# A change to a kernel

A Trainium2 kernel in Tile for eight cores. Each change is traced through the code before it is run; then its result is given, and at the end why.

## The inputs

From the reference program:

~~~python
D_MODEL = 1024
BATCH = 1
SEQ = 1024
DEPTH = 1
CTX_LEN = 256
GRID_W = 64
POOL_WIDTH = D_MODEL
POOL_GROUPS = 4
POOL_GROUP_DIM = POOL_WIDTH // POOL_GROUPS
POOL_WINDOWS = (2, 4, 8, 16)
N_HEADS = 16
QK_NOPE = 128
QK_ROPE = 64
V_DIM = 128
Q_LORA = 256
KV_LORA = 128
MLA_WIDTH = N_HEADS * V_DIM
ROPE_THETA = 10000.0
Q_BLOCK = 128
NORM_EPS = 1e-6
IN_SPLITS = (POOL_WIDTH, POOL_WIDTH, Q_LORA, KV_LORA + QK_ROPE, MLA_WIDTH, D_MODEL, D_MODEL)
IN_WIDTH = sum(IN_SPLITS)
kernel_name = "hybrid_pool_mla_prefix_dit_block"
_drawn_inputs = setup_float32
def setup_float32(seed: int = 0) -> dict:
    key = jax.random.key(0)
    ks = jax.random.split(key, 20)
    f32 = jnp.float32
    n = lambda k, shape, s: jax.random.normal(k, shape, f32) * s
    return {
        "x": n(ks[0], (BATCH, SEQ, D_MODEL), 1.0),
        "c": n(ks[1], (BATCH, D_MODEL), 1.0),
        "ctx": n(ks[2], (BATCH, CTX_LEN, D_MODEL), 1.0),
        "c_ctx": n(ks[3], (D_MODEL,), 1.0),
        "ada_w": n(ks[4], (DEPTH, D_MODEL, 3 * D_MODEL), D_MODEL ** -0.5),
        "ada_b": n(ks[5], (DEPTH, 3 * D_MODEL), 0.02),
        "norm_g": 1.0 + n(ks[6], (DEPTH, D_MODEL), 0.05),
        "w_in": n(ks[7], (DEPTH, D_MODEL, IN_WIDTH), D_MODEL ** -0.5),
        "b_gate": n(ks[8], (DEPTH, 2 * D_MODEL), 0.02),
        "w_pool": n(ks[9], (DEPTH, POOL_GROUPS, POOL_GROUP_DIM, POOL_GROUP_DIM), POOL_GROUP_DIM ** -0.5),
        "pool_scale": 1.0 + n(ks[10], (DEPTH, POOL_WIDTH), 0.1),
        "q_norm_g": 1.0 + n(ks[11], (DEPTH, Q_LORA), 0.05),
        "w_qb": n(ks[12], (DEPTH, Q_LORA, N_HEADS * (QK_NOPE + QK_ROPE)), Q_LORA ** -0.5),
        "kv_norm_g": 1.0 + n(ks[13], (DEPTH, KV_LORA), 0.05),
        "w_kvb": n(ks[14], (DEPTH, KV_LORA, N_HEADS * (QK_NOPE + V_DIM)), KV_LORA ** -0.5),
        "w_proj_pool": n(ks[15], (DEPTH, POOL_WIDTH, D_MODEL), POOL_WIDTH ** -0.5),
        "w_proj_mla": n(ks[16], (DEPTH, MLA_WIDTH, D_MODEL), MLA_WIDTH ** -0.5),
        "w_out": n(ks[17], (DEPTH, D_MODEL, D_MODEL), D_MODEL ** -0.5),
        "final_g": 1.0 + n(ks[18], (D_MODEL,), 0.05),
    }
def setup_float32(seed=0):
    import zlib
    import numpy as np
    out = dict(_drawn_inputs(seed))
    spreads = {}
    factors = {'ctx': 8.0,
     'ada_b': 4.093,
     'norm_g': 2.679,
     'b_gate': 8.0,
     'q_norm_g': 8.0,
     'kv_norm_g': 8.0}
    for name, (base, spread) in spreads.items():
        noise = np.random.default_rng([zlib.crc32(name.encode()), seed]).standard_normal(out[name].shape)
        drawn = base * np.exp(spread * noise) if base else spread * noise
        out[name] = __import__('jax').numpy.asarray(drawn.astype(out[name].dtype))
    for name, factor in factors.items():
        out[name] = (out[name] * factor).astype(out[name].dtype)
    return out
def setup_inputs():
    return {k: jnp.asarray(v).astype(jnp.bfloat16) for k, v in setup_float32(0).items()}
~~~

## The kernel

This version passes the check below. Parts that the changes do not touch are left out, as marked.

~~~python
import contextlib
import numpy as np
from concourse import mybir
import concourse.bass as bass
from concourse.libnrt import PhysicalAddress
from concourse.masks import make_identity
from concourse.replica_groups import get_dma_mask_from_physical, logical_to_physical_core_id
F32 = mybir.dt.float32
BF = mybir.dt.bfloat16
F16 = mybir.dt.float16
AF = mybir.ActivationFunctionType
ALU = mybir.AluOpType
AX = mybir.AxisListType
GROUPS = [list(range(8))]
SYNC = (mybir.DependencyClass.Sync, mybir.DependencyReason.DATA)
def input_shard_spec():
    cores = ("core_a", "core_b", "hbm")
    return {
        "ctx": (None, cores, None),
        "ada_w": (None, None, cores),
        "ada_b": (None, cores),
    }
def _tables():
    grid_w, half = 64, 32
    t_row = np.repeat(np.arange(16, dtype=np.float32), grid_w)
    t_col = np.tile(np.arange(grid_w, dtype=np.float32), 16)
# ... lines 27 to 31 left out
    tab = np.zeros((8, 128, 1040), np.float16)
# ... lines 33 to 55 left out
def kernel(tc, ins, outs):
    with contextlib.ExitStack() as es:
        E = mybir.EngineType
        es.enter_context(tc.manual_schedule(engines={E.PE, E.DVE, E.Activation, E.SP, E.Pool}))
        _body(tc, ins, outs, es)
def _body(tc, ins, outs, es):
# ... lines 62 to 64 left out
    w_in = ins["w_in"][0].rearrange("(k p) c -> p k c", p=128)
# ... lines 66 to 70 left out
    psr = es.enter_context(tc.psum_pool(name="psr", bufs=1))
    es0 = contextlib.ExitStack()
    ps0 = es0.enter_context(tc.psum_pool(name="ps0", bufs=5))
    def s_tile(shape, dt, name):
        return ps0.tile(shape, dt, name=name, tag="s")
    vec = sb.tile([16, 128], BF, name="vec")
    vec1 = sb.tile([11, 128], BF, name="vec1")
    vec2 = sb.tile([11, 128], BF, name="vec2")
    def rows(ap):
        return ap.rearrange("(k p) -> k p", p=128)
# ... lines 81 to 84 left out
    ada = wp.tile([128, 8, 384], BF, name="ada", tag="wch")
# ... lines 86 to 88 left out
    xh = sb.tile([48, 1024], BF, name="xh")
    pid = nc.sync.partition_id()
    xo = sb.tile([128, 1024], BF, name="xo")
# ... lines 92 to 96 left out
    wqkv = wp.tile([128, 8, 448], BF, name="wqkv", tag="wch")
    nc.sync.dma_start(out=wqkv[:, 0:4, :], in_=w_in[:, 0:4, 2048:2496])
    nc.sync.dma_start(out=wqkv[:, 4:6, :], in_=w_in[:, 4:6, 2048:2496])
    ones_b = sb.tile([128, 128], BF, name="ones_b")
    nc.vector.memset(ones_b[:], 1.0)
    def po_alloc(shape, dt, name):
        return psr.tile(shape, dt, name=name, tag="po")
    def sm_alloc(shape, dt, name):
        return psr.tile(shape, dt, name=name, tag="sm")
    def dummies(n):
        pdm = psr.tile([128, 128], F32, name="pdm", tag="f")
        for _ in range(n):
            nc.tensor.matmul(pdm[:], lhsT=ones_b[:], rhs=ones_b[:], start=True, stop=True, skip_group_check=True)
    dummies(26)
    idb = sb.tile([128, 128], BF, name="idb")
    make_identity(nc, idb[:])
    mhalf = sb.tile([128, 4], F32, name="mhalf")
    nc.gpsimd.memset(mhalf[:], -0.5)
    warm = sb.tile([128, 1], F32, name="warm")
    nc.scalar.activation(warm[:], mhalf[:, 0:1], AF.Tanh)
    idh = sb.tile([128, 128], F16, name="idh")
    nc.vector.tensor_copy(idh[:], idb[:])
    st = sb.tile([128, 8], F32, name="st")
    nc.vector.memset(st[:], 1.0)
    s3 = sb.tile([128, 4], F32, name="s3")
    nc.vector.memset(s3[:], 1.0)
    ones_h = sb.tile([128, 128], F16, name="ones_h")
# ... lines 124 to 127 left out
    qrp = sb.tile([128, 16, 128], F16, name="qrp")
    cka = sb.tile([128, 10, 129], F16, name="cka")
    nc.gpsimd.memset(qrp[:], 0.0)
    nc.gpsimd.memset(cka[:, :, 128:129], 1.0)
    krx = sb.tile([128, 8, 128], F16, name="krx")
    nc.vector.memset(krx[64:128], 0.0)
    def rsqrt(dst, src, eps=1e-6):
        nc.gpsimd.tensor_scalar(src, src, eps, None, ALU.add)
        nc.gpsimd.tensor_tensor(dst, src, mhalf[:, 0:1], ALU.pow)
    pv = s_tile([128, 16], BF, "pv")
    nc.tensor.transpose(pv[:], vec[:], idb[0:16, 0:16])
    vc = sb.tile([128, 16], F32, name="vc")
    nc.vector.tensor_copy(vc[:], pv[:])
    th = sb.tile([128, 16], F32, name="th")
    nc.scalar.activation(th[:], vc[:], AF.Tanh, scale=0.5)
    nc.vector.tensor_scalar(th[:], th[:], 0.5, 0.5, ALU.mult, ALU.add)
    sc = sb.tile([128, 2, 8], F16, name="sc")
# ... lines 145 to 148 left out
    vc1 = sb.tile([128, 11], F32, name="vc1")
# ... lines 150 to 157 left out
    adm = sb.tile([128, 3, 2], F32, name="adm")
    junk = sb.tile([128, 1024], BF, name="junk")
    junk2 = sb.tile([128, 1024], BF, name="junk2")
# ... lines 161 to 164 left out
    vc2 = sb.tile([128, 11], F32, name="vc2")
    ps_half = sb.tile([128, 8], F32, name="ps_half")
    nc.scalar.activation(junk[:, 512:1024], xo[:, 512:1024], AF.Square, scale=1.0 / 32, accum_out=st[:, 0:1])
    adg = sb.tile([128, 8, 6], F32, name="adg")
    with tc.collective(replica_groups=GROUPS, shared_outs=[adg[:]], sems=1) as cc:
# ... lines 170 to 177 left out
        nc.gpsimd.tensor_tensor(st[:, 3:4], st[:, 1:2], mhalf[:, 0:1], ALU.pow)
        cc.wait_inc(cc.sems[0], inc, acquire=[adg[:]])
    av = adg[:].rearrange("p r (i w) -> p (r i) w", w=2)
    dgh = sb.tile([48, 48], F16, name="dgh")
    dgx = sb.tile([128, 128], F16, name="dgx")
    nc.vector.tensor_scalar(dgx[:], idh[:], st[:, 2:3], None, ALU.mult)
    AB = sb.tile([128, 2, 8, 2], F32, name="AB")
# ... lines 185 to 193 left out
    def held(dma, src):
        tc.add_manual_dep(dma.ins, src.ins.name, mybir.DependencyInfo(*SYNC), reason="exchange goes first")
    held(nc.sync.dma_start(out=wqkv[:, 6:8, :], in_=w_in[:, 6:8, 2048:2496]), adm_i)
    tab = sb.tile([128, 1040], F16, name="tab")
    tab_src = d_tab[bass.ds(pid, 1)].rearrange("r p t -> (r p) t")
    nc.sync.dma_start(out=tab[:, 0:512], in_=tab_src[:, 0:512])
    wqbt, wkvt = [], []
    for g in range(4):
        t = sb.tile([128, 2, 768], BF, name=f"wqb{g}")
        wqbt.append(t)
        t = sb.tile([128, 1024], BF, name=f"wkv{g}")
        wkvt.append(t)
    def load_g0():
        nc.sync.dma_start(out=wqbt[0][:], in_=w_qb[:, :, 0:768])
        nc.sync.dma_start(out=wkvt[0][:], in_=ins["w_kvb"][0][:, 0:1024])
    def load_g(g, after=None):
        d1 = nc.sync.dma_start(out=wqbt[g][:], in_=w_qb[:, :, g * 768:(g + 1) * 768])
        d2 = nc.sync.dma_start(out=wkvt[g][:], in_=ins["w_kvb"][0][:, g * 1024:(g + 1) * 1024])
        if after is not None:
            held(d1, after)
    W = {}
    def load_w(nm, col, k0, dst=None, between=None):
        t = dst if dst is not None else wp.tile([128, 8, 512], BF, name="wch", tag="wch")
        src = ins[nm][0].rearrange("(k p) c -> p k c", p=128)[:, k0:k0 + 8, col:col + 512]
        for hh in range(2):
            nc.sync.dma_start(out=t[:, hh * 4:(hh + 1) * 4, :], in_=src[:, hh * 4:(hh + 1) * 4, :])
            if hh == 0 and between is not None:
                between()
        W[(nm, col, k0)] = t
    load_w("w_in", 2496, 0, between=load_g0)
    qan = sb.tile([128, 256], F16, name="qan")
    qaT = sb.tile([128, 2, 128], F16, name="qaT")
    qnT = sb.tile([128, 16, 128], F16, name="qnT", tag="A")
    qtT = sb.tile([128, 16, 128], F16, name="qtT")
    wkT = sb.tile([128, 16, 128], BF, name="wkT", tag="G")
    wqr = sb.tile([128, 2, 16, 64], BF, name="wqr", tag="B")
    qraw = sb.tile([128, 8, 128], F16, name="qraw", tag="D")
    rtmp = sb.tile([128, 8, 128], F16, name="rtmp", tag="E")
    ctmp = sb.tile([128, 8, 128], F16, name="ctmp", tag="F")
    bg = sb.tile([16, 128], BF, name="bg")
    bgT = sb.tile([128, 16], F32, name="bgT")
    rot_t = tab[:, 384:512]
    def q0(g, j0=0, j1=4):
        hs = slice(g * 4 + j0, g * 4 + j1)
        for k in range(2):
            nc.gpsimd.tensor_copy(wqr[:, k, hs], wqbt[g][:, k, j0 * 192:j1 * 192].rearrange("p (h c) -> p h c", c=192)[:, :, 128:192])
    def qA(g, alloc, copy, js=range(4)):
        n = len(js)
        pw = alloc([128, n, 128], BF, "pw")
        for i, j in enumerate(js):
            nc.tensor.transpose(pw[:, i, :], wkvt[g][:, j * 256:j * 256 + 128], idb[:])
        copy(wkT[:, g * 4 + js[0]:g * 4 + js[0] + n, :], pw[:])
    scratch, scratch_rd, deferred = [], [], []
    def qB(g, alloc, copy, js=range(4)):
        pn = alloc([128, len(js), 128], F32, "pn")
        for n, j in enumerate(js):
            for k in range(2):
                m = nc.tensor.matmul(pn[:, n, :], lhsT=wqbt[g][:, k, j * 192:j * 192 + 128], rhs=qaT[:, k, :],
                                 start=(k == 0), stop=(k == 1))
                scratch.append(m.ins)
        scratch_rd.append(copy(qnT[:, g * 4 + js[0]:g * 4 + js[-1] + 1, :], pn[:]))
    def qC(g, alloc, copy, js=range(2)):
        pr = alloc([128, len(js), 128], F32, "pr")
        for n, j in enumerate(js):
            for k in range(2):
                m = nc.tensor.matmul(pr[:, n, :], lhsT=wqr[:, k, g * 4 + 2 * j:g * 4 + 2 * j + 2, :].rearrange("p a c -> p (a c)"),
                                 rhs=qaT[:, k, :], start=(k == 0), stop=(k == 1))
                scratch.append(m.ins)
        scratch_rd.append(copy(qraw[:, g * 2 + js[0]:g * 2 + js[-1] + 1, :], pr[:]))
    def gscale(o, i):
        nc.scalar.activation(o, i, AF.Copy, scale=vc2[:, 2:3])
    def gscaled(o, i):
        deferred.append(lambda: gscale(o, i))
    def qD(g, alloc, copy, js=range(4)):
        pt = alloc([128, len(js), 128], F32, "pt")
        for n, j in enumerate(js):
            h = g * 4 + j
            nc.tensor.matmul(pt[:, n, :], lhsT=wkT[:, h, :], rhs=qnT[:, h, :], start=True, stop=True)
        copy(qtT[:, g * 4 + js[0]:g * 4 + js[-1] + 1, :], pt[:])
    def qE(g, alloc, act, js=range(2), defer=None):
        n = len(js)
        gs = slice(g * 2 + js[0], g * 2 + js[-1] + 1)
        prr = alloc([128, n, 128], F32, "prr")
        nc.tensor.matmul(prr[:], lhsT=rot_t, rhs=qraw[:, gs, :], start=True, stop=True)
        cosb = tab[:, 128:256].unsqueeze(1).to_broadcast([128, n, 128])
        sinb = tab[:, 256:384].unsqueeze(1).to_broadcast([128, n, 128])
        eng = nc.gpsimd if act else nc.vector
        eng.tensor_tensor(ctmp[:, gs, :], qraw[:, gs, :], cosb, ALU.mult)
        def fin_rope():
            if act:
                nc.scalar.copy(rtmp[:, gs, :], prr[:])
                eng.tensor_tensor(rtmp[:, gs, :], rtmp[:, gs, :], sinb, ALU.mult)
            else:
                eng.tensor_tensor(rtmp[:, gs, :], prr[:], sinb, ALU.mult)
            qv = qrp[:].rearrange("p (a two) t -> p a two t", two=2)
            eng.tensor_tensor(qv[0:64, gs, 0, :], ctmp[0:64, gs, :], rtmp[0:64, gs, :], ALU.add)
            eng.tensor_tensor(qv[0:64, gs, 1, :], ctmp[64:128, gs, :], rtmp[64:128, gs, :], ALU.add)
        if defer is None:
            fin_rope()
        else:
            defer.append(fin_rope)
    kx = sb.tile([128, 8, 128], F16, name="kx")
    kcr = sb.tile([128, 8, 64], F16, name="kcr")
    with tc.collective(replica_groups=GROUPS, shared_outs=[krx[:], kx[:], kcr[:], cka[:]], sems=4) as cc:
        gh = sb.tile([128, 8], F16, name="gh")
        nc.gpsimd.tensor_scalar(gh[:], av[:, 16:24, 0], 0.5, None, ALU.mult)
        hx = sb.tile([128, 8, 176], F16, name="hx")
        tmpc = sb.tile([128, 8, 48], F32, name="tmpc")
        pay = sb.tile([128, 256], F16, name="pay")
        payc = sb.tile([32, 256], F16, name="payc")
        nc.vector.tensor_scalar(dgh[:], idh[0:48, 0:48], st[0:48, 3:4], None, ALU.mult)
        pxh = s_tile([128, 8, 48], F32, "pxh")
        for k in range(8):
            nc.tensor.matmul(pxh[:, k, :], lhsT=xh[:, k * 128:(k + 1) * 128], rhs=dgh[:], start=True, stop=True)
        for k in range(4):
            nc.vector.tensor_scalar(hx[:, k, 8:136], pxo[k], AB[:, 0, k, 0:1], AB[:, 1, k, 0:1], ALU.mult, ALU.add)
        nc.vector.tensor_tensor(tmpc[:, :, 0:32], pxh[:, :, 0:32], AB[:, 0, :, 1:2].to_broadcast([128, 8, 32]), ALU.mult)
        nc.vector.tensor_tensor(hx[:, :, 144:176], tmpc[:, :, 0:32], AB[:, 1, :, 1:2].to_broadcast([128, 8, 32]), ALU.add)
        for k in range(4, 8):
            nc.scalar.activation(hx[:, k, 8:136], pxo[k], AF.Identity, bias=AB[:, 1, k, 0:1], scale=AB[:, 0, k, 0:1])
        pq = s_tile([128, 192], F32, "pq")
        pqq = s_tile([128, 256], F32, "pqq")
        pc = s_tile([32, 192], F32, "pc")
        order = (0, 4, 1, 5, 2, 6, 3, 7)
        for n, k in enumerate(order):
            nc.tensor.matmul(pq[:], lhsT=hx[:, k, 8:136], rhs=wqkv[:, k, 256:448], start=(n == 0), stop=(n == 7))
            nc.tensor.matmul(pqq[:], lhsT=hx[:, k, 8:136], rhs=wqkv[:, k, 0:256], start=(n == 0), stop=(n == 7))
        for kc in range(8):
            nc.tensor.matmul(pc[:], lhsT=hx[:, kc, 144:176], rhs=wqkv[:, kc, 256:448], start=(kc == 0), stop=(kc == 7))
        g0 = psr.tile([128, 4, 128], F32, name="pg", tag="f")
        g0_todo = [(k, j) for k in range(8) for j in range(4)]
        def gate0(n):
            for k, j in g0_todo[:n]:
                nc.tensor.matmul(g0[:, j, :], lhsT=W[("w_in", 2496, 0)][:, k, j * 128:(j + 1) * 128], rhs=hx[:, k, 8:136],
                                 start=(k == 0 and j == 0), stop=(k == 7), skip_group_check=True)
            del g0_todo[:n]
        r3 = sb.tile([128, 3], F32, name="r3")
        def addeps(n, p=128):
            nc.vector.tensor_scalar(s3[0:p, n:n + 1], s3[0:p, n:n + 1], 1e-6, None, ALU.add)
        def powr(n, p=128):
            nc.gpsimd.tensor_tensor(r3[0:p, n:n + 1], s3[0:p, n:n + 1], mhalf[0:p, 0:1], ALU.pow)
        nc.vector.memset(pay[:, 192:256], 0.0)
        nc.vector.memset(payc[:, 192:256], 0.0)
        nc.scalar.activation(junk[:, 0:128], pq[:, 0:128], AF.Square, scale=128 ** -0.5, accum_out=s3[:, 0:1])
        nc.scalar.activation(junk[:, 0:256], pqq[:], AF.Square, scale=1.0 / 16, accum_out=s3[:, 2:3])
        t1 = sb.tile([128, 64], F32, name="t1")
        t2 = sb.tile([128, 64], F32, name="t2")
        kv4 = pq[:, 128:192].rearrange("p (s h j) -> p s h j", s=2, h=2)
        sn4 = tab[:, 64:128].rearrange("p (s h j) -> p s h j", s=2, h=2)
        t24 = t2[:].rearrange("p (s h j) -> p s h j", s=2, h=2)
        nc.vector.tensor_tensor(t1[:], pq[:, 128:192], tab[:, 0:64], ALU.mult)
        addeps(0)
        powr(0)
# ... lines 347 to 349 left out
        powr(2)
        nc.vector.tensor_tensor(pay[:, 128:192], t1[:], t2[:], ALU.add)
        nc.scalar.copy(pay[:, 0:128], pq[:, 0:128])
        nc.scalar.copy(qan[:], pqq[:])
        nc.scalar.activation(junk[0:32, 0:128], pc[:, 0:128], AF.Square, scale=128 ** -0.5, accum_out=s3[0:32, 1:2])
        ppr = s_tile([128, 128], F32, "ppr")
        gate0(4)
        nc.tensor.matmul(ppr[:], lhsT=pay[:, 128:256], rhs=idh[:], start=True, stop=True)
        gate0(4)
        mineR = sb.tile([64, 128], F16, name="mineR")
        nc.scalar.copy(mineR[:], ppr[0:64, :])
        inc0 = cc.remote_dma_broadcast_einops(krx[0:64], mineR[:], remote_sem=cc.sems[0], repeat="R p f -> S p R f")
        dgk = sb.tile([128, 128], F16, name="dgk")
        nc.vector.tensor_scalar(dgk[:], idh[:], r3[:, 0:1], None, ALU.mult)
        addeps(1, 32)
        powr(1, 32)
        q0(0)
        ppt = s_tile([128, 128], F32, "ppt")
        nc.tensor.matmul(ppt[:], lhsT=pay[:, 0:128], rhs=dgk[:], start=True, stop=True)
        dgq = sb.tile([128, 128], F16, name="dgq")
        nc.scalar.activation(dgq[:], idh[:], AF.Copy, scale=r3[:, 2:3])
        nc.scalar.copy(payc[:, 0:192], pc[:])
        mineL = sb.tile([128, 128], F16, name="mineL")
        nc.vector.tensor_copy(mineL[:], ppt[:])
        payN = sb.tile([128, 128], F16, name="payN")
        nc.vector.tensor_scalar(payN[:], pay[:, 0:128], r3[:, 0:1], None, ALU.mult)
        inc1 = cc.remote_dma_broadcast_einops(kx[:], mineL[:], remote_sem=cc.sems[1], repeat="R p f -> S p R f")
        gate0(8)
        pqa = s_tile([128, 2, 128], F32, "pqa")
        for j in range(2):
            nc.tensor.matmul(pqa[:, j, :], lhsT=qan[:, j * 128:(j + 1) * 128], rhs=dgq[:], start=True, stop=True)
        dgc = sb.tile([32, 32], F16, name="dgc")
        nc.vector.tensor_scalar(dgc[:], idh[0:32, 0:32], r3[0:32, 1:2], None, ALU.mult)
        nc.vector.tensor_tensor(qaT[:], pqa[:], vc2[:, 0:2].unsqueeze(2).to_broadcast([128, 2, 128]), ALU.mult)
        ppc = s_tile([128, 64], F32, "ppc")
        nc.tensor.matmul(ppc[:, 32:64], lhsT=payc[:, 128:256], rhs=idh[0:32, 0:32], start=True, stop=True)
        nc.tensor.matmul(ppc[:, 0:32], lhsT=payc[:, 0:128], rhs=dgc[:], start=True, stop=True)
        mineC = sb.tile([128, 64], F16, name="mineC")
        mineC_i = nc.scalar.copy(mineC[:], ppc[:])
        pgt = po_alloc([8, 128], F16, "pgt")
        nc.tensor.transpose(pgt[:], gh[:], idh[:])
        gr = sb.tile([8, 128], F16, name="gr")
        nc.scalar.copy(gr[:], pgt[:])
        qA(0, sm_alloc, nc.vector.tensor_copy)
        nc.vector.tensor_tensor(tmpc[:, :, 32:48], pxh[:, :, 32:48], AB[:, 0, :, 0:1].to_broadcast([128, 8, 16]), ALU.mult)
        inc2 = cc.remote_dma_broadcast_einops(kcr[:], mineC[:], remote_sem=cc.sems[2], repeat="R p f -> S p R f")
        inc3 = cc.remote_dma_broadcast_einops(cka[:, 0:8, 0:128], payN[:], remote_sem=cc.sems[3], repeat="R p f -> S p R f")
        qB(0, s_tile, nc.scalar.copy, (0, 1))
        qC(0, s_tile, nc.vector.tensor_copy, (0,))
        gate0(2)
        qD(0, s_tile, gscale, (0, 1))
        qE(0, s_tile, False, (0,))
        nc.vector.tensor_scalar(ps_half[:], vc2[:, 3:11], 0.5, None, ALU.mult)
        qB(0, po_alloc, nc.scalar.copy, (2, 3))
        qC(0, sm_alloc, nc.vector.tensor_copy, (1,))
        load_g(1, mineC_i)
        q0(1)
        cc.wait_inc(cc.sems[0], inc0, acquire=[krx[:]])
        cc.wait_inc(cc.sems[1], inc1, acquire=[kx[:]])
        cc.wait_inc(cc.sems[2], inc2, acquire=[kcr[:]])
        cc.wait_inc(cc.sems[3], inc3, acquire=[cka[:, 0:8, 0:128]])
    nc.sync.dma_start(out=tab[:, 512:1040], in_=tab_src[:, 512:1040])
    nc.sync.dma_start(out=bg[:], in_=ins["b_gate"].rearrange("a (k p) -> (a k) p", p=128))
    mb = tab[:, 1024:1040].unsqueeze(1).to_broadcast([128, 8, 16])
    nc.gpsimd.tensor_tensor(tmpc[:, :, 32:48], tmpc[:, :, 32:48], AB[:, 1, :, 0:1].to_broadcast([128, 8, 16]), ALU.add)
    nc.gpsimd.tensor_tensor(hx[:, :, 0:8], tmpc[:, :, 32:40], mb[:, :, 0:8], ALU.mult)
    nc.gpsimd.tensor_tensor(hx[:, :, 136:144], tmpc[:, :, 40:48], mb[:, :, 8:16], ALU.mult)
    load_w("w_in", 3008, 0)
    load_w("w_in", 0, 0)
    load_g(2)
    load_w("w_in", 512, 0)
    load_w("w_in", 3520, 0)
    load_g(3)
    dram = es.enter_context(tc.tile_pool(name="dram", bufs=1, space=bass.MemoryType.DRAM))
    gd = dram.tile([8, 128], F16, name="gd")
    nc.sync.dma_start(out=gd[:], in_=gr[:])
    load_w("w_in", 1024, 0)
    wpool = sb.tile([128, 4, 2, 256], BF, name="wpool")
    nc.sync.dma_start(out=wpool[:], in_=ins["w_pool"][0].rearrange("g (k p) d -> p g k d", p=128))
    load_w("w_in", 1536, 0)
    load_w("w_in", 4032, 0)
    load_w("w_in", 4544, 0)
    fgb = sb.tile([128, 1024], BF, name="fgb")
    nc.sync.dma_start(out=fgb[:], in_=ins["final_g"].rearrange("(a d) -> a d", a=1).to_broadcast([128, 1024]))
    gbc = sb.tile([128, 1024], F16, name="gbc")
    nc.sync.dma_start(out=gbc[:], in_=gd[:].rearrange("r p -> (r p)").unsqueeze(0).to_broadcast([128, 1024]))
    wo = [sb.tile([128, 8, 512], BF, name=f"wo{i}") for i in range(2)]
    load_w("w_out", 0, 0, dst=wo[0])
    load_w("w_in", 5056, 0)
    load_w("w_in", 5568, 0)
    load_w("w_out", 512, 0, dst=wo[1])
    load_w("w_in", 6080, 0)
    for i in range(2):
        load_w("w_proj_pool", 512 * i, 0)
    for k0 in range(2):
        for i in range(2):
            load_w("w_proj_mla", 512 * i, 8 * k0)
    kcx = sb.tile([128, 2, 2, 128], F16, name="kcx")
    for a in range(2):
        nc.scalar.copy(kcx[:, a].rearrange("p b t -> p (b t)").rearrange("p (r t) -> p r t", t=32),
                       kcr[:, :, a * 32:(a + 1) * 32])
    def key(a, kt):
        return (kx, krx)[a][:, kt, :] if kt < 8 else kcx[:, a, kt - 8, :]
    es0.close()
    psS = es.enter_context(tc.psum_pool(name="psS", bufs=1, reuse_waits="tile"))
    S = psS.tile([128, 2, 10, 128], F32, name="S")
    Sbank = S[:].rearrange("p a k q -> p (a k q)")
    zT = sb.tile([128, 16, 128], BF, name="zT")
    gm2 = sb.tile([128, 16, 128], BF, name="gm2")
    gp2 = sb.tile([128, 8, 128], BF, name="gp2")
    H = {}
    s0_ins, s1_ins = [], []
    def scores(h, after4=None, kts=None):
        for kt in kts or (range(10) if h % 2 == 0 else (2, 3, 4, 5, 6, 7, 8, 9, 0, 1)):
            shared = (kt >= 8) if h % 2 == 0 else (kt < 2)
            if after4 is not None and kt == (5, 7)[h % 2]:
                after4()
            for a, q in enumerate((qtT, qrp)):
                m = nc.tensor.matmul(S[:, h % 2, kt, :], lhsT=key(a, kt), rhs=q[:, h, :], start=(a == 0), stop=(a == 1), skip_group_check=True)
                if h == 0:
                    s0_ins.append(m.ins)
                else:
                    if kts:
                        s1_ins.append(m.ins)
                    for n in (("dsub1",) if shared else ("dmax", "dsub0", "dsub1")):
                        if n in H[h - 1]:
                            tc.declare_no_dep(m.ins, H[h - 1][n].ins, reason="other banks")
    def d_max(h):
        mx = at.tile([128, 128], BF, name="mx", tag="mx")
        d = nc.vector.tensor_reduce(mx[:], S[:, h % 2].rearrange("p k q -> p q k"), axis=AX.X, op=ALU.max)
        H[h] = dict(mx=mx, dmax=d)
        return d
    def p_maxT(h):
        pm = psr.tile([128, 128], BF, name="pm", tag="sm")
        nc.tensor.transpose(pm[:], H[h]["mx"][:], idb[:])
        H[h]["pm"] = pm
    def d_maxT(h):
        pm = H[h]["pm"]
        nm = at.tile([128, 1], BF, name="nm", tag="nm")
        nc.vector.reduce_max(nm[:], pm[:], axis=AX.X)
        H[h]["nm"] = nm
    def p_bcast(h):
        pb = psr.tile([128, 128], F32, name="pb", tag="sm")
        nc.tensor.matmul(pb[:], lhsT=H[h]["nm"][:].to_broadcast([128, 128]), rhs=idb[:], start=True, stop=True)
        mbc = at.tile([128, 128], F32, name="mbc", tag="mbc")
        nc.scalar.copy(mbc[:], pb[:])
        H[h]["pb"] = mbc
    def d_sub(h):
        sx = at.tile([128, 10, 128], F32, name="sx", tag="sx")
        parts = (slice(8, 10), slice(0, 8)) if h % 2 == 0 else (slice(0, 2), slice(2, 10))
        for n, b in enumerate(parts):
            nb = b.stop - b.start
            d = nc.vector.tensor_tensor(sx[:, b, :], S[:, h % 2, b, :], H[h]["pb"][:].unsqueeze(1).to_broadcast([128, nb, 128]), ALU.subtract)
            H[h][f"dsub{n}"] = d
            if h == 15:
                for m in pm_ins:
                    tc.declare_no_dep(d.ins, m.ins, reason="other banks")
            if h == 0:
                for m in s1_ins + scratch + [r.ins for r in scratch_rd]:
                    tc.declare_no_dep(d.ins, m, reason="other banks")
        H[h]["sx"] = sx
    def a_exp(h):
        P = at.tile([128, 10, 128], BF, name="P", tag="P")
        nc.scalar.activation(P[:], H[h]["sx"][:], AF.Exp, scale=192 ** -0.5)
        H[h]["P"] = P
    def p_pv(h, mid=None, at_kt=0):
        po = psr.tile([128, 129], F32, name="po", tag="po")
        for kt in range(10):
            if mid is not None and kt == at_kt:
                mid()
            nc.tensor.matmul(po[:], lhsT=H[h]["P"][:, kt, :], rhs=cka[:, kt, :], start=(kt == 0), stop=(kt == 9))
        H[h]["po"] = po
    def d_rcp(h):
        ri = at.tile([128, 1], F32, name="ri", tag="ri")
        nc.vector.reciprocal(ri[:], H[h]["po"][:, 128:129])
        H[h]["ri"] = ri
    def a_oc(h):
        ri = H[h]["ri"]
        oc = at.tile([128, 128], F16, name="oc", tag="oc")
        nc.scalar.activation(oc[:], H[h]["po"][:, 0:128], AF.Copy, scale=ri[:])
        H[h]["oc"] = oc
    def p_oT(h):
        poT = psr.tile([128, 128], F16, name="poT", tag="po")
        nc.tensor.transpose(poT[:], H[h]["oc"][:], idh[:])
        H[h]["poT"] = poT
    def a_oT(h):
        poT = H[h]["poT"]
        ocT = at.tile([128, 128], F16, name="ocT", tag="ocT")
        gscale(ocT[:], poT[:])
        H[h]["ocT"] = ocT
    def p_wv(h):
        pz = psr.tile([128, 128], F32, name="pz", tag="po")
        g, j = h // 4, h % 4
        nc.tensor.matmul(pz[:], lhsT=wkvt[g][:, j * 256 + 128:j * 256 + 256], rhs=H[h]["ocT"][:], start=True, stop=True)
        H[h]["pz"] = pz
    def d_z(h):
        nc.vector.scalar_tensor_tensor(zT[:, h, :], H[h]["pz"][:], 0.5, gm2[:, h, :], ALU.mult, ALU.mult)
    def f_alloc(shape, dt, name):
        return psr.tile(shape, dt, name=name, tag="f")
    def gate_evac(p, dst, a, n):
        tg = at.tile([128, 4, 128], F16, name="tg", tag="tg")
        xg = at.tile([128, 4, 128], F16, name="xg", tag="xg")
        nc.scalar.activation(tg[:, 0:n], p, AF.Tanh, scale=0.5)
        nc.scalar.copy(xg[:, 0:n], p)
        nc.gpsimd.tensor_tensor(tg[:, 0:n], tg[:, 0:n], xg[:, 0:n], ALU.mult)
        if dst is gp2:
            nc.gpsimd.tensor_tensor(tg[:, 0:n], tg[:, 0:n], xg[:, 0:n], ALU.add)
            nc.gpsimd.tensor_tensor(dst[:, a:a + n, :], tg[:, 0:n],
                                    ps_half[:, a:a + n].unsqueeze(2).to_broadcast([128, n, 128]), ALU.mult)
        else:
            nc.gpsimd.tensor_tensor(dst[:, a:a + n, :], tg[:, 0:n], xg[:, 0:n], ALU.add)
    def f_gate(dst, base, g, part=None, kouter=False, js=range(4)):
        w = W[("w_in", base, 0)]
        box = {} if part is None else {"p": part}
        def mm(j, k):
            def go():
                if not box:
                    box["p"] = f_alloc([128, 4, 128], F32, "pg")
                nc.tensor.matmul(box["p"][:, j, :], lhsT=w[:, k, j * 128:(j + 1) * 128], rhs=hx[:, k, 8:136],
                                 start=(k == 0 and (j == 0 or not kouter)), stop=(k == 7), skip_group_check=kouter)
            return go
        def evac():
            gate_evac(box["p"][:, js[0]:js[-1] + 1, :], dst, g * 4 + js[0], len(js))
        if part is not None:
            return [], evac
        if kouter:
            return [mm(j, k) for k in range(8) for j in range(4)], evac
        return [mm(j, k) for j in js for k in range(8)], evac
    uT = sb.tile([128, 8, 144], F32, name="uT")
    dT = sb.tile([128, 8, 128], F16, name="dT")
    zpT = sb.tile([128, 8, 128], BF, name="zpT")
    def pool_part(g):
        src = uT[:, 2 * g:2 * g + 2, :]
        width = 144
        for lv in range(g + 1):
            step = 1 << lv
            dst = a1.tile([128, 2, 144], F32, name=f"pl{lv % 2}", tag=f"pl{lv % 2}")
            width -= step
            nc.gpsimd.tensor_tensor(dst[:, :, 0:width], src[:, :, 0:width], src[:, :, step:step + width], ALU.add)
            src = dst
        o = 8 - (1 << g)
        m = a1.tile([128, 2, 128], F32, name="plm", tag="plm")
        cb = tab[:, 512 + g * 128:640 + g * 128].unsqueeze(1).to_broadcast([128, 2, 128])
        nc.gpsimd.tensor_tensor(m[:], src[:, :, o:o + 128], cb, ALU.mult)
        nc.gpsimd.tensor_tensor(dT[:, 2 * g:2 * g + 2, :], m[:], uT[:, 2 * g:2 * g + 2, 8:136], ALU.subtract)
    def f_u(tiles, extra=None):
        box = {}
        def alloc():
            if not box:
                t = f_alloc([128, 512], F32, "pu")
                box["p"] = t[:, 0:len(tiles) * 144].rearrange("p (n t) -> p n t", t=144)
                box["g"] = t[:, 384:512]
        def mm(n, ct, k):
            def go():
                alloc()
                w = W[("w_in", 512 * (ct // 4), 0)]
                c0 = (ct % 4) * 128
                nc.tensor.matmul(box["p"][:, n, :], lhsT=w[:, k, c0:c0 + 128], rhs=hx[:, k, 0:144],
                                 start=(k == 0), stop=(k == 7))
            return go
        def mmg(k):
            def go():
                alloc()
                dst, base, g, j = extra
                nc.tensor.matmul(box["g"], lhsT=W[("w_in", base, 0)][:, k, j * 128:(j + 1) * 128], rhs=hx[:, k, 8:136],
                                 start=(k == 0), stop=(k == 7))
            return go
        def evac():
            nc.scalar.copy(uT[:, tiles[0]:tiles[-1] + 1, :], box["p"])
            if extra is not None:
                dst, base, g, j = extra
                gate_evac(box["g"].unsqueeze(1), dst, g * 4 + j, 1)
            for g in range(4):
                if 2 * g + 1 in tiles:
                    pool_part(g)
        mms = [mm(n, ct, k) for n, ct in enumerate(tiles) for k in range(8)]
        return mms + ([mmg(k) for k in range(8)] if extra is not None else []), evac
    def f_pool(hf):
        box = {}
        def mm(j, k):
            def go():
                if not box:
                    box["p"] = psr.tile([128, 4, 128], F32, name="pp", tag="sm")
                g, e = (hf * 4 + j) // 2, j % 2
                nc.tensor.matmul(box["p"][:, j, :], lhsT=wpool[:, g, k, e * 128:(e + 1) * 128], rhs=dT[:, 2 * g + k, :],
                                 start=(k == 0), stop=(k == 1))
            return go
        def evac():
            tp = a1.tile([128, 4, 128], F32, name="tp", tag="tp")
            nc.scalar.copy(tp[:], box["p"][:])
            for e in range(0, 4, 2):
                a = hf * 4 + e
                nc.gpsimd.tensor_tensor(zpT[:, a:a + 2, :], tp[:, e:e + 2, :], gp2[:, a:a + 2, :], ALU.mult)
        return [mm(j, k) for j in range(4) for k in range(2)], evac
    late = {}
    def lazy(name, shape, dt, tag):
        if name not in late:
            late[name] = sb.tile(shape, dt, name=name, tag=tag)
        return late[name]
    def f_m(i):
        w = W[("w_in", 4544 + 512 * i, 0)]
        box = {}
        def mm(j, k):
            def go():
                if not box:
                    box["p"] = f_alloc([128, 4, 128], F32, "pmg")
                nc.tensor.matmul(box["p"][:, j, :], lhsT=w[:, k, j * 128:(j + 1) * 128], rhs=hx[:, k, 8:136], start=(k == 0), stop=(k == 7))
            return go
        def evac():
            thm = lazy("thm", [128, 4, 512], F16, "A")
            for j in range(4):
                nc.scalar.activation(thm[:, i, j * 128:(j + 1) * 128], box["p"][:, j, :], AF.Tanh, scale=0.5, bias=bgT[:, i * 4 + j:i * 4 + j + 1])
        return [mm(j, k) for j in range(4) for k in range(8)], evac
    def f_pp(i, kouter=False):
        w = W[("w_proj_pool", 512 * i, 0)]
        box = {}
        def mm(j, k):
            def go():
                if not box:
                    box["p"] = f_alloc([128, 4, 128], F32, "py")
                nc.tensor.matmul(box["p"][:, j, :], lhsT=w[:, k, j * 128:(j + 1) * 128], rhs=zpT[:, k, :],
                                 start=(k == 0 and (j == 0 or not kouter)), stop=(k == 7), skip_group_check=kouter)
            return go
        def evac():
            mgp = lazy("mgp", [128, 2, 512], BF, "B")
            yp = a1.tile([128, 512], F32, name="yp", tag="tp")
            yt = a1.tile([128, 512], F32, name="yt", tag="yt")
            nc.scalar.copy(yp[:], box["p"][:].rearrange("p a t -> p (a t)"))
            nc.gpsimd.tensor_tensor(yt[:], late["thm"][:, i, :], yp[:], ALU.mult)
            nc.gpsimd.tensor_tensor(mgp[:, i, :], yt[:], yp[:], ALU.add)
        return [mm(j, k) for k in range(8) for j in range(4)] if kouter else [mm(j, k) for j in range(4) for k in range(8)], evac
    def CPd(o, i):
        deferred.append(lambda: nc.scalar.copy(o, i))
    def qp(fn, g, alloc=sm_alloc):
        return [lambda: fn(g, alloc, gscaled if fn is qD else CPd)], None
    def qe(g, alloc=sm_alloc):
        return [lambda: qE(g, alloc, True, defer=deferred)], None
    def q2(f1, f2):
        def go():
            t = sm_alloc([128, 4, 128], F32, "ec")
            f1(lambda shape, dt, name: t[:, 0:2].bitcast(BF).rearrange("p a (b t) -> p (a b) t", t=128) if dt == BF else t[:, 0:2])
            f2(lambda *a: t[:, 2:4])
        return [go], None
    CP = nc.scalar.copy
    fillers = {
        0: [f_gate(gm2, 2496, 0, g0)],
        1: [f_gate(gm2, 3008, 1, None, True), qe(1, po_alloc)],
        2: [f_u([0, 1, 2]), qp(qA, 1)],
        3: [f_u([3, 4, 5]), qp(qD, 1)],
        4: [f_u([6, 7], (gm2, 3520, 2, 0)), q2(lambda al: qA(2, al, CPd), lambda al: qC(2, al, CPd))],
        5: [f_gate(gm2, 3520, 2, js=(1, 2, 3)), qp(qB, 2)],
        6: [f_gate(gp2, 1024, 0), q2(lambda al: qA(3, al, CPd), lambda al: qE(2, al, True, defer=deferred))],
        7: [f_gate(gp2, 1536, 1), qp(qD, 2)],
        8: [f_gate(gm2, 4032, 3), qp(qB, 3)],
        9: [f_m(0), qp(qD, 3)],
        10: [f_m(1), qp(qC, 3)],
        11: [f_m(2), qe(3)],
        12: [f_m(3), f_pool(0)],
        13: [f_pp(0, True), f_pool(1)],
        14: [f_pp(1)],
    }
    def fgroup(s, i):
        fs = fillers.get(s, [])
        if i == 0:
            return fs[0] if fs else ([], None)
        return [f for x in fs[1:] for f in x[0]], [x[1] for x in fs[1:] if x[1] is not None]
    pm_ins = []
    def pm_mm(hs, js=range(8)):
        for h in hs:
            for j in js:
                w = W[("w_proj_mla", 512 * (j // 4), 8 * (h // 8))]
                m = nc.tensor.matmul(Sbank[:, j * 128:(j + 1) * 128], lhsT=w[:, h % 8, (j % 4) * 128:(j % 4 + 1) * 128],
                                     rhs=zT[:, h, :], start=(h == 0 and j % 4 == 0), stop=(h == 15), skip_group_check=True)
                pm_ins.append(m)
                for d in ("dmax", "dsub0", "dsub1"):
                    if d in H.get(15, {}):
                        tc.declare_no_dep(m.ins, H[15][d].ins, reason="other banks")
    def ctx_rows(alloc):
        pk = alloc([128, 2, 128], F16, "pk")
        for j in range(2):
            nc.tensor.transpose(pk[:, j, :], key(0, 8 + j), idh[:])
        nc.scalar.copy(cka[:, 8:10, 0:128], pk[:])
    def s_scratch(b):
        return lambda shape, dt, name: Sbank[:, b * 512:b * 512 + shape[1] * 128].rearrange("p (j t) -> p j t", t=128)
    scores(0)
    dm0 = d_max(0)
    qE(0, po_alloc, True, (1,))
    qD(0, sm_alloc, gscale, (2, 3))
    gate0(6)
    del scratch[:], scratch_rd[:]
    qB(1, s_scratch(3), CP)
    qC(1, s_scratch(4), CP)
    rb, rc = (r.ins for r in scratch_rd)
    for m in scratch:
        tc.declare_no_dep(m, dm0.ins, reason="other banks")
    for r in (rb, rc):
        for m in s0_ins + [dm0.ins]:
            tc.declare_no_dep(r, m, reason="other banks")
    for m in scratch[8:]:
        tc.declare_no_dep(rb, m, reason="other banks")
        tc.declare_no_dep(m, rb, reason="other banks")
    for m in scratch[:8]:
        tc.declare_no_dep(rc, m, reason="other banks")
    gate0(3)
    p_maxT(0)
    d_maxT(0)
    gate0(len(g0_todo))
    pbg = psr.tile([128, 16], BF, name="pbg", tag="po")
    nc.tensor.transpose(pbg[:], bg[:], idb[0:16, 0:16])
    nc.vector.tensor_scalar(bgT[:], pbg[:], 0.5, None, ALU.mult)
    p_bcast(0)
    fillers[0][0][1]()
    scores(1, None, (2, 3, 4, 5, 6, 7, 8, 9))
    ctx_rows(sm_alloc)
    d_sub(0)
    pieces = [(0, 512), (512, 768), (768, 1024)]
    py2 = [None] * 3
    def residual(n):
        c0, c1 = pieces[n]
        py2[n] = psr.tile([128, c1 - c0], F32, name="pw2", tag=("f", "sm", "po")[n])
        nc.tensor.matmul(py2[n][:], lhsT=idb[:], rhs=xo[:, c0:c1], start=True, stop=False)
    pend = None
    for s in range(1, 16):
        mm0, ev0 = fgroup(s, 0)
        mm1, ev1 = fgroup(s, 1)
        def early():
            if s >= 2:
                for f in mm1:
                    f()
                p_oT(s - 2)
                a_oT(s - 2)
        if s == 3:
            q0(2)
        if pend is not None:
            pend()
        scores(s, early, (0, 1) if s == 1 else None)
        if s == 1:
            for f in mm0[:8]:
                f()
            del mm0[:8]
            for f in mm1:
                f()
            a_exp(0)
        for f in deferred + ev1:
            f()
        del deferred[:]
        if s > 1:
            a_exp(s - 1)
# ... lines 798 to 821 left out
        if s == 15:
            pm_mm((2,), range(6, 8))
        p_pv(s - 1, lambda: p_bcast(s), 6 if nb > na else 8)
        d_rcp(s - 1)
        if 1 <= s:
# ... lines 827 to 838 left out
        if s in (9, 11, 13, 15):
            n = (9, 11, 13, 15).index(s)
            i, kk = n // 2, (n % 2) * 4
            nc.gpsimd.tensor_tensor(wo[i][:, kk:kk + 4, :], wo[i][:, kk:kk + 4, :],
                                    gbc[:, i * 512:(i + 1) * 512].unsqueeze(1).to_broadcast([128, 4, 512]), ALU.mult)
        pend = ev0
    fall = [wp.tile([128, 8, 512], BF, name="fall", tag="wch") for _ in range(2)]
# ... lines 846 to 865 left out
    mgT = sb.tile([128, 8, 128], BF, name="mgT", tag="E")
    mgf = mgT[:].rearrange("p a t -> p (a t)")
    thm, mgp = late["thm"], late["mgp"]
    sf = sb.tile([128, 5], F32, name="sf")
    reads = []
    def merge(q):
        sl = slice((q % 2) * 256, (q % 2) * 256 + 256)
        tm = at.tile([128, 256], BF, name="tm", tag="tm")
        reads.append(nc.vector.scalar_tensor_tensor(tm[:], thm[:, 2 + q // 2, sl], 1.0, Sbank[:, q * 256:(q + 1) * 256], ALU.add, ALU.mult))
        nc.vector.tensor_tensor(mgf[:, q * 256:(q + 1) * 256], tm[:], mgp[:, q // 2, sl], ALU.add)
    pm_mm((15,), range(4))
    merge(0)
# ... lines 878 to 885 left out
    def wo_mm(n, ks):
        c0, c1 = pieces[n]
        for k in ks:
            nc.tensor.matmul(py2[n][:], lhsT=mgT[:, k, :], rhs=wo[c0 // 512][:, k, c0 % 512:c0 % 512 + c1 - c0], start=False, stop=(k == 7))
    for n in range(3):
        wo_mm(n, (0, 1))
# ... lines 892 to 894 left out
    yf = sb.tile([128, 1024], F32, name="yf")
    fin = sb.tile([128, 1024], BF, name="fin", tag="F")
    for n, (c0, c1) in enumerate(pieces):
        nc.scalar.activation(junk[:, c0:c1], py2[n][:], AF.Square, scale=1.0 / 32, accum_out=sf[:, n:n + 1])
        if n == 1:
            nc.vector.scalar_tensor_tensor(sf[:, 3:4], sf[:, 0:1], 1e-6, sf[:, 1:2], ALU.add, ALU.add)
        if n == 2:
            nc.vector.tensor_tensor(sf[:, 2:3], sf[:, 2:3], sf[:, 3:4], ALU.add)
        nc.vector.tensor_tensor(yf[:, c0:c1], py2[n][:], fgb[:, c0:c1], ALU.mult)
    nc.gpsimd.tensor_tensor(sf[:, 4:5], sf[:, 2:3], mhalf[:, 0:1], ALU.pow)
# ... lines 905 to 907 left out
    def land(rank, n):
        c0, c1 = cols[n]
        return one[:, c0:c1] if rank == 1 else dst[n][:, rank, :]
    def parcel(rank, n):
        return next(i for i, (rs, ns) in enumerate(parcels) if rank in rs and n in ns)
    with tc.collective(replica_groups=GROUPS, shared_outs=[f[:] for f in fall], sems=7) as cc:
        for n, (c0, c1) in enumerate(cols):
            if n % 2 == 0:
                nc.vector.tensor_scalar(fin[:, c0:c1], yf[:, c0:c1], sf[:, 4:5], None, ALU.mult)
            else:
                nc.scalar.activation(fin[:, c0:c1], yf[:, c0:c1], AF.Copy, scale=sf[:, 4:5])
        for arm in tc.SwitchCoreId([mybir.EngineType.Pool], n=128):
            rank = arm.logical % 8
# ... lines 921 to 924 left out
            if rank:
                for n, (c0, c1) in enumerate(cols):
                    cc.remote_dma(land(rank, n), fin[:, c0:c1], remote_sem=cc.sems[parcel(rank, n)],
                                  pid=to.pnc, routing_id=to.rid, dma_engine_mask=masks[rank])
            else:
                cc.wait_entry_barrier(synchronizes=[f[:] for f in fall])
                for i, (rs, ns) in enumerate(parcels):
                    cc.wait_inc(cc.sems[i], len(ns) * sum(bin(masks[r]).count("1") for r in rs),
                                acquire=[land(r, n) for n in ns for r in rs])
    ov = out[0].rearrange("(r p) d -> p r d", p=128)
    def store(r0, r1, n, c0, c1):
        nc.sync.dma_start(out=ov[:, r0:r1, n * 512 + c0:n * 512 + c1], in_=fall[n][:, r0:r1, c0:c1])
# ... lines 937 to 948 left out
~~~

## The check

Each version is built for the chip and then run in the instruction-level simulator with its race detector on. The run must end, and the outputs must be finite and agree with the reference within bounds. A version can fail by a data race, a semaphore race, a deadlock, NaN or inf, wrong values, a read of memory that it has not written, or a refusal by the build. The simulator fills memory that was never written with NaN and refuses most reads of bytes that still belong to an earlier tile. Tile gives a tile its slot at its first write; tiles of one tag take their slots in the order in which the code first writes them, while other ready work may be reordered; a deadlock over slots is found when the kernel is built.

## Change 1, to the kernel above

~~~diff
--- before.py
+++ after.py
@@ -386,19 +386,20 @@
         nc.tensor.matmul(ppc[:, 0:32], lhsT=payc[:, 0:128], rhs=dgc[:], start=True, stop=True)
         mineC = sb.tile([128, 64], F16, name="mineC")
         mineC_i = nc.scalar.copy(mineC[:], ppc[:])
+        qA(0, sm_alloc, nc.vector.tensor_copy)
+        inc2 = cc.remote_dma_broadcast_einops(kcr[:], mineC[:], remote_sem=cc.sems[2], repeat="R p f -> S p R f")
+        inc3 = cc.remote_dma_broadcast_einops(cka[:, 0:8, 0:128], payN[:], remote_sem=cc.sems[3], repeat="R p f -> S p R f")
+        qB(0, s_tile, nc.scalar.copy, (0, 1))
+        qC(0, s_tile, nc.vector.tensor_copy, (0,))
         pgt = po_alloc([8, 128], F16, "pgt")
         nc.tensor.transpose(pgt[:], gh[:], idh[:])
         gr = sb.tile([8, 128], F16, name="gr")
         nc.scalar.copy(gr[:], pgt[:])
-        qA(0, sm_alloc, nc.vector.tensor_copy)
+        gate0(4)
+        qD(0, s_tile, gscale, (0,))
+        qD(0, s_tile, gscale, (1,))
+        qE(0, s_tile, False, (0,))
         nc.vector.tensor_tensor(tmpc[:, :, 32:48], pxh[:, :, 32:48], AB[:, 0, :, 0:1].to_broadcast([128, 8, 16]), ALU.mult)
-        inc2 = cc.remote_dma_broadcast_einops(kcr[:], mineC[:], remote_sem=cc.sems[2], repeat="R p f -> S p R f")
-        inc3 = cc.remote_dma_broadcast_einops(cka[:, 0:8, 0:128], payN[:], remote_sem=cc.sems[3], repeat="R p f -> S p R f")
-        qB(0, s_tile, nc.scalar.copy, (0, 1))
-        qC(0, s_tile, nc.vector.tensor_copy, (0,))
-        gate0(2)
-        qD(0, s_tile, gscale, (0, 1))
-        qE(0, s_tile, False, (0,))
         nc.vector.tensor_scalar(ps_half[:], vc2[:, 3:11], 0.5, None, ALU.mult)
         qB(0, po_alloc, nc.scalar.copy, (2, 3))
         qC(0, sm_alloc, nc.vector.tensor_copy, (1,))
@@ -408,13 +409,9 @@
         cc.wait_inc(cc.sems[1], inc1, acquire=[kx[:]])
         cc.wait_inc(cc.sems[2], inc2, acquire=[kcr[:]])
         cc.wait_inc(cc.sems[3], inc3, acquire=[cka[:, 0:8, 0:128]])
+    load_w("w_in", 3008, 0)
     nc.sync.dma_start(out=tab[:, 512:1040], in_=tab_src[:, 512:1040])
     nc.sync.dma_start(out=bg[:], in_=ins["b_gate"].rearrange("a (k p) -> (a k) p", p=128))
-    mb = tab[:, 1024:1040].unsqueeze(1).to_broadcast([128, 8, 16])
-    nc.gpsimd.tensor_tensor(tmpc[:, :, 32:48], tmpc[:, :, 32:48], AB[:, 1, :, 0:1].to_broadcast([128, 8, 16]), ALU.add)
-    nc.gpsimd.tensor_tensor(hx[:, :, 0:8], tmpc[:, :, 32:40], mb[:, :, 0:8], ALU.mult)
-    nc.gpsimd.tensor_tensor(hx[:, :, 136:144], tmpc[:, :, 40:48], mb[:, :, 8:16], ALU.mult)
-    load_w("w_in", 3008, 0)
     load_w("w_in", 0, 0)
     load_g(2)
     load_w("w_in", 512, 0)
@@ -690,11 +687,15 @@
             f1(lambda shape, dt, name: t[:, 0:2].bitcast(BF).rearrange("p a (b t) -> p (a b) t", t=128) if dt == BF else t[:, 0:2])
             f2(lambda *a: t[:, 2:4])
         return [go], None
+    def gate_bias(al):
+        pbg = al()[:, 0, :].bitcast(BF)[:, 0:16]
+        nc.tensor.transpose(pbg, bg[:], idb[0:16, 0:16])
+        deferred.append(lambda: nc.scalar.activation(bgT[:], pbg, AF.Copy, scale=0.5))
     CP = nc.scalar.copy
     fillers = {
         0: [f_gate(gm2, 2496, 0, g0)],
         1: [f_gate(gm2, 3008, 1, None, True), qe(1, po_alloc)],
-        2: [f_u([0, 1, 2]), qp(qA, 1)],
+        2: [f_u([0, 1, 2]), q2(lambda al: qA(1, al, CPd), gate_bias)],
         3: [f_u([3, 4, 5]), qp(qD, 1)],
         4: [f_u([6, 7], (gm2, 3520, 2, 0)), q2(lambda al: qA(2, al, CPd), lambda al: qC(2, al, CPd))],
         5: [f_gate(gm2, 3520, 2, js=(1, 2, 3)), qp(qB, 2)],
@@ -750,15 +751,15 @@
         tc.declare_no_dep(m, rb, reason="other banks")
     for m in scratch[:8]:
         tc.declare_no_dep(rc, m, reason="other banks")
-    gate0(3)
     p_maxT(0)
     d_maxT(0)
     gate0(len(g0_todo))
-    pbg = psr.tile([128, 16], BF, name="pbg", tag="po")
-    nc.tensor.transpose(pbg[:], bg[:], idb[0:16, 0:16])
-    nc.vector.tensor_scalar(bgT[:], pbg[:], 0.5, None, ALU.mult)
     p_bcast(0)
     fillers[0][0][1]()
+    mb = tab[:, 1024:1040].unsqueeze(1).to_broadcast([128, 8, 16])
+    nc.gpsimd.tensor_tensor(tmpc[:, :, 32:48], tmpc[:, :, 32:48], AB[:, 1, :, 0:1].to_broadcast([128, 8, 16]), ALU.add)
+    nc.gpsimd.tensor_tensor(hx[:, :, 0:8], tmpc[:, :, 32:40], mb[:, :, 0:8], ALU.mult)
+    nc.gpsimd.tensor_tensor(hx[:, :, 136:144], tmpc[:, :, 40:48], mb[:, :, 8:16], ALU.mult)
     scores(1, None, (2, 3, 4, 5, 6, 7, 8, 9))
     ctx_rows(sm_alloc)
     d_sub(0)
~~~

### Trace

1. The hunks in order.
 - Hunk 1: the `pgt`/`gr` block and the `tmpc[:, :, 32:48]` read of `pxh` move later. `qA(0)`, `inc2`, `inc3`, `qB(0, s_tile, ..., (0, 1))` and `qC(0, ..., (0,))` move earlier. `gate0(2)` becomes `gate0(4)`, and one two-head `qD` becomes two one-head calls. Tags: `s` (5 slots), `po`, `sm`, `f`.
 - Hunk 2: `load_w("w_in", 3008, 0)` goes ahead of the `tab[:, 512:1040]` and `bg` loads. `mb` and three Pool instructions leave this place.
 - Hunk 3: new `gate_bias`. Filler 2 changes from `qp(qA, 1)` to a `q2` of `qA(1)` and `gate_bias`, tag `sm`.
 - Hunk 4: `gate0(3)` and the `po` tile `pbg` with its DVE evacuation are removed. The three Pool instructions return after `fillers[0][0][1]()`.

2. Slots of tag `s`. Does holding `pxh` longer starve the five slots? `pxh` is written first and now stays live past `qE(0, s_tile, False, (0,))`. Strict rotation would already put `ppt` (sixth from `pxh`) on its slot, with DVE reading `ppt` for `mineL` before it reads `pxh`. That order existed before and builds, so slots come from whatever is free. Tiles by first write after `pxh`: `pq`, `pqq`, `pc`, `ppr`, `ppt`, `pqa`, `ppc`, `pn`, `pr`, `pt`, `pt`, `prr`.
 - At `ppt`: `pxh` and `pc` are live. `pq`, `pqq` and `ppr` have had their last read written (`pay` copy, `qan` copy, `mineR` copy).
 - At `pn`: `mineC` has read `ppc` and `qaT` has read `pqa`, so only `pxh` is held.
 - At the second `pt`: `pn`, `pr` and the first `pt` each have their evacuation written already.
 - At `prr`: the same. Even with one slot pinned, the tile four places back has always been evacuated by an earlier instruction.

 No wait points forward: the `pxh` read waits for nothing that needs its slot.

3. Data order inside hunk 1. Heads 0 and 1 in `qD` read `wkT[:, 0]` and `wkT[:, 1]`, from `qA(0)` by DVE copy, and `qnT[:, 0:2]`, from the `qB` ACT copy. Both are written before. `qD(..., (0,))` allocates `[128, 1, 128]` and stores `qtT[:, 0:1, :]`. `(1,)` stores `qtT[:, 1:2, :]`. Together they equal the old slice `0:2`. `qE` reads `qraw[:, 0:1]`, from `qC(..., (0,))`. `inc2` needs `mineC` and `inc3` needs `payN`, both written above, and each keeps its semaphore index and the matching `wait_inc`.

4. Tag `po`: `pgt` is released by the ACT copy to `gr`. The next tile, the `pn` of `qB(0, po_alloc, ..., (2, 3))`, is written later on PE. On ACT the `gr` copy follows the `qB` copy and precedes `gscale`. It depends only on PE's transpose, which comes before those `qD` matmuls. There is no cycle. On `sm`, `qA(0)`'s `pw` is evacuated by DVE before `qC(0, sm_alloc, ..., (1,))` writes its `pr`.

5. Gate counts: 32 pairs. Old: 4+4+8+2+6+3, then 5. New: 4+4+8+4 = 20, `gate0(6)` makes 26, and `gate0(len(g0_todo))` issues the last 6. `start` holds only at pair (0, 0), in the first call; the last pair is (7, 3). Does a later `start=True` clear this bank's bits? `f` has one slot and `g0` owns it until `gate_evac`. The neighbouring groups use other tags, hence other banks.

6. Hunk 2 on the SP queue. The order of `wch` first writes is still 2496, 3008, 0, and so on. The pool's `bufs` is in left-out lines. Could 3008, now ahead of the `tab` load, wait on something that needs `tab[:, 512:1040]`? The printed `wch` tiles before it are `ada`, `wqkv` and 2496. The first two are read before or inside the collective. 2496 is last read by `gate0`, which takes `hx[:, k, 8:136]`, and those columns come from DVE and ACT with `AB`, not from `mb`. Scores and `qE` use `tab` below column 512. So even the worst slot count closes no loop. `bg` likewise has its first reader only at s = 2.

7. The Pool instructions. `mb` reads `tab[:, 1024:1040]`, whose DMA is issued earlier in the text. `tmpc[:, :, 32:48]` comes from the DVE multiply in the collective, also earlier. `hx[:, :, 0:8]` and `hx[:, :, 136:144]` are first read by `f_u([0, 1, 2])`, `hx[:, k, 0:144]`. Those matmuls are filler group 0 of s = 2, while the writes are traced before `scores(1, ...)`, so the RAW is recorded. Gates at s = 1 read 8:136 only. All operands are in SBUF, which suits Pool. A Pool instruction reading the previous one's `tmpc` stays within the same partitions.

8. `gate_bias` shapes. `t` is `[128, 4, 128]` F32, 2 KiB, one bank. `qA(1)` gets `t[:, 0:2]` as BF, rearranged to `[128, 4, 128]`, bytes 0 to 1023. `al()` returns `t[:, 2:4]`; `[:, 0, :]` is `[128, 128]` F32, and as BF with `[0:16]` it is bytes 1024 to 1055. The transpose takes `bg` `[16, 128]` and a 16×16 identity to `[128, 16]` BF: dtypes match, and the run is even and word aligned. The Trainium skill's PSUM page says 2-byte transposes go word by word and clear the bank's bits; here everything else in the bank is also a non-accumulating transpose, so no sum is lost.

9. `gate_bias` timing. Is `t` read before both writers finish, or reused too soon? At s = 2, `early` runs `go` at kt 5: four transposes, then the bias transpose, all on PE. The two deferred ACT reads are flushed after `scores`: the `wkT[:, 4:8]` copy, then `bgT`. ACT copying bytes 0 to 1023 during the PE transpose would be a same-bank collision, but both accesses are to one tile in one bank, written PE first, and Tile tracks dependencies by bank. The next `sm` tile waits for both reads. `qD(1)` wants `wkT` at s = 3; `f_m(0)` wants `bgT` at s = 9. `AF.Copy` with `scale=0.5` gives the value the DVE multiply gave.

10. Removed `pbg`: nothing else names it. Tag `po` then goes from `qE(0, po_alloc, True, (1,))`'s `prr`, whose `fin_rope` runs at once, to `qE(1, po_alloc)` at s = 1, flushed from `deferred` before that step's `p_pv`.

11. Do the `declare_no_dep` lines lose cover now that `pxh` is read last? `es0.close()` follows that read, and PE's first write of `S` is `scores(0)`, ahead of the bank 3 and 4 scratch matmuls. The exclusions name only instructions on `S`, none of the `ps0` readers. The old last DVE reader was `prr`; the new one is a few DVE instructions later. `reuse_waits="tile"` is not shown in detail, but the named exclusions cannot remove a wait on `pxh`.

12. Weighing: no fault was found. The riskiest new access is the `pbg` transpose sharing the `ec` bank with `wkT`'s source; it is closed by `deferred.append(...)`, which places both ACT reads after both PE writes. The longer life of `pxh` ranks second, closed by each `s` tile's prompt evacuation. The forecast is a pass, with small residual doubt over slot reuse at `S` and the unseen `wch` count.

Verdict before the run: it passes the check (chance of passing: 88 in 100).

### Result

The version passed the check.

## Why change 1 passed

A near version read memory that it had not written, or went out of bounds:

~~~text
concourse.bass_interp.WorkerFailure: Worker process crashed during simulation: 1 (exit code 1), 3 (exit code 1), 4 (exit code 1), 5 (exit code 1), 6 (exit code 1), 7 (exit code 1), 8 (exit code 1)
Worker 1 raised RuntimeError: Attempt to read data for sbuf tensor tab_298 (id: 37) accessed memory that's uninitialized
(The other workers' errors are in this exception's `raised`, and on stderr.)
~~~

From that version to this one:

~~~diff
--- before.py
+++ after.py
@@ -410,8 +410,4 @@
         cc.wait_inc(cc.sems[2], inc2, acquire=[kcr[:]])
         cc.wait_inc(cc.sems[3], inc3, acquire=[cka[:, 0:8, 0:128]])
-    mb = tab[:, 1024:1040].unsqueeze(1).to_broadcast([128, 8, 16])
-    nc.gpsimd.tensor_tensor(tmpc[:, :, 32:48], tmpc[:, :, 32:48], AB[:, 1, :, 0:1].to_broadcast([128, 8, 16]), ALU.add)
-    nc.gpsimd.tensor_tensor(hx[:, :, 0:8], tmpc[:, :, 32:40], mb[:, :, 0:8], ALU.mult)
-    nc.gpsimd.tensor_tensor(hx[:, :, 136:144], tmpc[:, :, 40:48], mb[:, :, 8:16], ALU.mult)
     load_w("w_in", 3008, 0)
     nc.sync.dma_start(out=tab[:, 512:1040], in_=tab_src[:, 512:1040])
@@ -761,4 +757,8 @@
     p_bcast(0)
     fillers[0][0][1]()
+    mb = tab[:, 1024:1040].unsqueeze(1).to_broadcast([128, 8, 16])
+    nc.gpsimd.tensor_tensor(tmpc[:, :, 32:48], tmpc[:, :, 32:48], AB[:, 1, :, 0:1].to_broadcast([128, 8, 16]), ALU.add)
+    nc.gpsimd.tensor_tensor(hx[:, :, 0:8], tmpc[:, :, 32:40], mb[:, :, 0:8], ALU.mult)
+    nc.gpsimd.tensor_tensor(hx[:, :, 136:144], tmpc[:, :, 40:48], mb[:, :, 8:16], ALU.mult)
     scores(1, None, (2, 3, 4, 5, 6, 7, 8, 9))
     ctx_rows(sm_alloc)
~~~

The easiest place to break is the read of `mb = tab[:, 1024:1040]`. Only `nc.sync.dma_start(out=tab[:, 512:1040], ...)` writes those columns. A dependency comes from what was traced before an instruction, so a read traced ahead of that DMA gets no wait on it.

In the near version the three Pool instructions stand directly after the `cc.wait_inc` lines, ahead of `load_w("w_in", 3008, 0)` and the `tab` load. The two `hx` products then read columns that nothing has written, and worker 1 reports `tab_298` as uninitialized. The message names the tensor, not the instruction; the two versions differ only in the place of these four lines, and of them only the two products read `tab`.

Here the same lines follow `fillers[0][0][1]()`, after the load, so the read waits for the DMA. They still precede the first reader of the edge columns, `rhs=hx[:, k, 0:144]` in `f_u([0, 1, 2])` at s = 2; gates read only `8:136`.

The other moves hold too. `tmpc[:, :, 32:48]` is multiplied before the add. `g0` receives 4+4+8+4+6 pairs and then the last 6, 32 in all. `gate_bias` puts its transpose in bytes 1024 to 1055 of a bank whose other user is also a transpose, and both ACT reads are deferred.

The trace in hindsight. The forecast was right. Step 7 decided it: the `tab` DMA is "earlier in the text" and the edge columns are first read by `f_u`. Step 2 holds: at `ppt`, `pxh` and `pc` still have reads to come, and over five slots strict rotation would put `ppt`, sixth counting `pxh`, on the slot of `pxh`. Step 9 is one step early in "`f_m(0)` wants `bgT` at s = 9": its matmuls run at s = 9, but `bgT` is read in its `evac`, which `pend = ev0` leaves to the start of s = 10. The order is safe either way. Steps 6 and 11 leaned on the unseen `bufs` of `wch` and the meaning of `reuse_waits`; the pass settles both doubts for this build and the simulator. Chip behaviour was not run.

To carry over. When a load and a consumer of its columns are both moved, check that the consumer is still traced after the DMA that writes exactly those columns and before the first reader of its own output.
